# A change to a kernel

A Trainium2 kernel in raw Bass. Each change is traced through the code before it is run; then its result is given, and at the end why.

## The inputs

From the reference program:

~~~python
D_MODEL = 2048
BATCH = 1
SEQ = 256
DEPTH = 2
MLA_HEADS = 8
Q_LORA = 512
KV_LORA = 512
NOPE_DIM = 128
ROPE_DIM = 64
V_DIM = 128
ROPE_THETA = 10000.0
DIL_HEADS = 8
DIL_HEAD_DIM = 128
DIL_BRANCHES = ((128, 1), (512, 4), (2048, 16))
DIL_WIDTH = DIL_HEADS * DIL_HEAD_DIM
BLK = 128
IN_COLS = Q_LORA + KV_LORA + ROPE_DIM + 3 * DIL_WIDTH
MIX_WIDTH = MLA_HEADS * V_DIM + DIL_WIDTH
S5_GROUP = 16
S5_GROUPS = D_MODEL // S5_GROUP
S5_STATE = 64
FFN_HIDDEN = -(-8 * D_MODEL // (3 * 256)) * 256
PLE_DIM = 256
DEEPNORM_ALPHA = (2.0 * DEPTH) ** 0.25
DEEPNORM_BETA = (8.0 * DEPTH) ** -0.25
NEG = -1e30
kernel_name = 'hybrid_mla_dilated_s5_block'
~~~

The reference program's inputs, by name, type and shape:

~~~text
x: float32 [1, 256, 2048]
p: float32 [2, 1, 256, 256]
positions: int32 [1, 256]
attn_w_in: float32 [1, 2048, 4160]
mla_q_norm: float32 [1, 512]
mla_w_q_b: float32 [1, 512, 1536]
mla_kv_norm: float32 [1, 512]
mla_w_kv_b: float32 [1, 512, 2048]
attn_w_out: float32 [1, 2048, 2048]
s5_a_re: float32 [1, 128, 64]
s5_a_im: float32 [1, 128, 64]
s5_log_dt: float32 [1, 128]
s5_b_re: float32 [1, 128, 64, 16]
s5_b_im: float32 [1, 128, 64, 16]
s5_c_re: float32 [1, 128, 16, 64]
s5_c_im: float32 [1, 128, 16, 64]
s5_d: float32 [1, 2048]
s5_w_glu: float32 [1, 2048, 4096]
ln1_g: float32 [2, 2048]
ln1_b: float32 [2, 2048]
ffn_w_in: float32 [2, 2048, 11264]
ffn_w_out: float32 [2, 5632, 2048]
ple_w: float32 [2, 256, 2048]
ple_gate_w: float32 [2, 2048, 2048]
ln2_g: float32 [2, 2048]
ln2_b: float32 [2, 2048]
~~~

## The kernel

This version passes the check below. Parts that the changes do not touch are left out, as marked.

~~~python
from contextlib import ExitStack
import numpy as np
import concourse.bass as bass
from concourse import mybir
F32 = mybir.dt.float32
F32R = mybir.dt.float32r
I32 = mybir.dt.int32
ALU = mybir.AluOpType
ACT = mybir.ActivationFunctionType
AX_X = mybir.AxisListType.X
P = 128
TOK = 256
TT = TOK // P
D = 2048
KT = D // P
WB = 512
RING = 4
LAT = 512
HEADS = 8
HD = 128
ROPE = 64
HALF = ROPE // 2
FFN = 5632
FA, FB = 12, 10
# ... lines 25 to 30 left out
GROUP = 16
PAIRS = D // GROUP // 2
SUB = 4
SLOTS = TOK // SUB
PW = 2 * GROUP
ROUND = 12582912.0
PHASES = {}
_c = _b = 0
for _name, _n, _per in [("win", 8, 8), ("kpe", 1, 8), ("qb", 3, 2), ("kvb", 4, 2), ("wout", 4, 8),
                        ("ple0", 4, 1), ("gate0", 4, 8), ("inA0", FA, 8), ("outA0", 4, FA), ("inB0", FB, 8), ("outB0", 4, FB),
                        ("glu", 8, 8),
                        ("ple1", 4, 1), ("gate1", 4, 8), ("inA1", FA, 8), ("outA1", 4, FA), ("inB1", FB, 8), ("outB1", 4, FB)]:
    PHASES[_name] = (_n, _per, _c, _b)
    _c += _n * _per
    _b += _n if not _name.startswith("ple") else 0
def lin(const, coef=0, i=None):
    return const if i is None else i * coef + const
# ... lines 48 to 57 left out
def build(nc, t, out):
    KB = 1024
    base = 16512
    with ExitStack() as ctx:
        def at(name, shape, kb, dt=F32):
            return nc.alloc_sbuf_tensor_at(name, shape, dt, offset=base + int(kb * KB))
        def sem(name):
            return ctx.enter_context(nc.semaphore(name))
# ... lines 66 to 68 left out
        XH = at("x_hi", [P, KT, TOK], 48, F32R)
        XL = at("x_lo", [P, KT, TOK], 64, F32R)
        RES = at("res", [P, TT, D], 80)
# ... lines 72 to 80 left out
        QP = at("q_pe", [P, HEADS // 2, TOK], 144)
        KP = at("k_pe", [P, TOK], 148)
        KN = at("k_nope", [P, HEADS, TOK], 152)
        VM = at("v_mla", [P, TT, HEADS * HD], 160)
        STG = at("stage", [P, 2, TT, WB], 168)
        SM = at("s_masked", [P, 2, 3 * P], 176)
        PR = at("probs", [P, 2, 3 * P], 179)
        PT = at("probs_t", [P, 2, 3 * P], 182)
        NG = at("norm_gain", [P, 2 * LAT], 185)
# ... lines 90 to 99 stand in the diff
        BR = at("s5_bt_raw", [P, 8, 2, PW], 177)
        BT = at("s5_bt", [P, 8, 2, PW], 179)
        BX = at("s5_bt_tmp", [P, 8, PW], 181)
        DG = at("s5_skip", [P, KT, PW], 182)
        KTAB = at("s5_k", [P, KT, SUB, PW], 184)
        PW_T = at("s5_pow", [P, 18, PAIRS], 192.5)
        KK = at("s5_toeplitz", [P, PAIRS, P], 48)
        H4 = at("h_steps", [SLOTS, PAIRS, SUB, PW], 112)
        HQ = [at(f"h_quarter{n}", [SLOTS, SUB, WB], kb) for n, kb in enumerate((192.5, 176))]
# ... lines 109 to 113 left out
        TS = [at(f"s5_table{n}", [P, 4, 2, P], kb) for n, kb in enumerate(slot_kb)]
# ... lines 115 to 130 left out
        PS = ctx.enter_context(nc.psum_tensor("ps", [P, 8, WB], F32))
        A = PS[:, 0:4, :].rearrange("p (a t) n -> p a t n", t=TT)
        TP = PS[:, 4:6, :].rearrange("p a (k n) -> p a k n", k=2)
        Y = PS[:, 6:8, :]
        coef_dram = nc.dram_tensor("s5_coef_dram", (PAIRS, SUB * 2 * P), F32, kind="Internal").ap()
        e_dram = nc.dram_tensor("s5_e_dram", (KT, P, 4 * 2 * P), F32, kind="Internal").ap()
        c_dram = nc.dram_tensor("s5_c_dram", (KT, P, 4 * 2 * P), F32, kind="Internal").ap()
# ... lines 138 to 141 left out
        raw_full = [sem(f"raw_full{s}") for s in range(RING)]
        hi_ready, lo_ready, w_used = sem("hi_ready"), sem("lo_ready"), sem("w_used")
        x_in = [sem(f"x_in{n}") for n in range(4)]
        bias_in = sem("bias_in")
        ident_in, p_in, p1_in, const_in, gb_in, late_in = sem("ident_in"), sem("p_in"), sem("p1_in"), sem("const_in"), sem("gb_in"), sem("late_in")
        acc_free = sem("acc_free")
        turn_done = sem("turn_done")
        turn_hi = sem("turn_hi")
        turned = sem("turned")
        staged = sem("staged")
        v_step = sem("v_step")
        sq_sum = sem("sq_sum")
        trig = sem("trig")
        s_done, s_masked, nmax, p_exp, p_ready = sem("s_done"), sem("s_masked"), sem("nmax"), sem("p_exp"), sem("p_ready")
        p_turned, pt_ready, pv_done, mix_hi, mix_ready = sem("p_turned"), sem("pt_ready"), sem("pv_done"), sem("mix_hi"), sem("mix_ready")
        ln_quarter = sem("ln_quarter")
        ln_scalars = sem("ln_scalars")
        ln_act, ln_pool = sem("ln_act"), sem("ln_pool")
        ple_ready, gate_act, silu_done, hid_ready = sem("ple_ready"), sem("gate_act"), sem("silu_done"), sem("hid_ready")
# ... lines 161 to 168 stand in the diff
        scan = [sem("scan_low"), sem("scan_high")]
        y_done, z_half, z_act, z_turned, z_hi, z_split = sem("y_done"), sem("z_half"), sem("z_act"), sem("z_turned"), sem("z_hi"), sem("z_split")
        stored = sem("stored")
        TG = {}
        n = 0
        for name, count in [("x", 8), ("p0", 1), ("lat", 4), ("qk", 8), ("kpe", 1), ("qn", 4), ("qp", 2), ("kn", 4),
                            ("ln10", 8), ("hid0", FA + FB), ("p1", 1), ("ln11", 8),
                            ("hid1", FA + FB)]:
# ... lines 177 to 191 left out
        def _(sp):
            xv = t["x"].rearrange("(t p) n -> p t n", p=P)
            def load_x(q4):
                cols = slice(WB * q4, WB * (q4 + 1))
                sp.dma_start(RES[:, :, cols], xv[:, :, cols]).then_inc(x_in[q4], 16)
            load_x(0)
            load_x(1)
            def load(w, local, c, coef, i, width):
                if c >= RING:
                    sp.wait_ge(lo_ready, lin(c - RING + 1, coef, i))
                src = w[bass.ds(lin(local, coef, i), 1)].rearrange("a p (k n) -> (a p) k n", k=2)
                sp.dma_start(RAW[:, c % RING, :, 0:width], src).then_inc(raw_full[c % RING], 16)
            def phase(name, weight, width=WB, first=0):
                nb, per, c0, _ = PHASES[name]
                w, total = t[weight], nb * per
                if c0 == 0:
                    for j in range(first):
                        load(w, j, j, 0, None, width)
                        if j < 2:
                            load_x(2 + j)
                if (total - first) % RING:
                    for j in range(first, total):
                        load(w, j, c0 + j, 0, None, width)
                elif total - first == RING:
                    for j in range(first, total):
                        load(w, j, c0 + j, 0, None, width)
                else:
                    with sp.Fori(0, (total - first) // RING) as i:
                        for j in range(RING):
                            load(w, first + j, c0 + first + j, RING, i, width)
            def s5_loads():
                def glu_chunks(first, last):
                    for j in range(first, last):
                        load(t["w_glu"], j, PHASES["glu"][2] + j, 0, None, WB)
                glu_chunks(0, RING)
                def input_table(tile):
# ... lines 228 to 234 stand in the diff
                    input_table(tile)
                glu_chunks(RING, 2 * RING - 1)
                sp.wait_ge(w_used, PHASES["glu"][2])
                for q4 in range(4):
                    quarter_normed(sp, 4 + q4 + 1)
                    if q4 >= 2:
                        sp.wait_ge(h4_split, q4 - 1)
                    cols = slice(WB * q4, WB * (q4 + 1))
                    for q in range(TT):
                        sp.dma_start(HQ[q4 % 2][32 * q:32 * q + 32, :, :], RES[:, q, cols]).then_inc(h4_in[q4 % 2], 16)
                glu_chunks(2 * RING - 1, 2 * RING)
                sp.wait_ge(h4_split, 4)
                for tile in range(4, KT):
                    if tile >= 6:
                        sp.wait_ge(e_done, tile - 5)
                    input_table(tile)
                for n in range(KT):
                    if n < 6:
                        sp.wait_ge(e_done, KT)
                    elif n == 6:
                        sp.wait_ge(e_turned, KT)
                    elif n >= 10:
                        sp.wait_ge(y_done, n - 9)
                    sp.dma_start(TS[n % 10][:], c_dram[n].rearrange("p (a c n) -> p a c n", a=4, c=2)).then_inc(ts_in[n % 10], 16)
            phase("win", "w_in", first=RING)
# ... lines 260 to 263 left out
            for layer in range(LAYERS):
                if layer:
                    s5_loads()
                    phase("glu", "w_glu", first=2 * RING)
# ... lines 268 to 270 left out
            for q4 in range(4):
                quarter_normed(sp, 12 + q4 + 1)
                cols = slice(WB * q4, WB * (q4 + 1))
                sp.dma_start(ov[:, :, cols], RES[:, :, cols]).then_inc(stored, 16)
            sp.wait_ge(stored, 64)
        @block.tensor
        def _(pe):
            def chunk(c, coef, i, hi, lo, kt, depth, acc, width=WB):
                pe.wait_ge(lo_ready, lin(c + 1, coef, i))
                s = c % RING
                for k in range(2):
                    for q in range(TT):
                        cols = slice(q * P, (q + 1) * P)
                        o = A[:, acc, q, 0:width]
# ... lines 285 to 288 left out
                last.then_inc(w_used, 1)
            def acc_ready(b, coef=0, i=None):
                if b >= 2:
                    pe.wait_ge(acc_free, lin(b - 1, coef, i))
            def turn(g, src, col, coef=0, i=None):
                if g >= 2:
                    pe.wait_ge(turned, lin(g - 1, coef, i))
# ... lines 296 to 308 left out
            for b in range(8):
                acc_ready(b0 + b)
                for j in range(per):
# ... lines 312 to 319 left out
                    if j == 3 and 1 <= b <= 6:
                        pe.wait_ge(staged, b)
                        first = TG["lat"] + 2 * (b - 1) if b <= 2 else TG["qk"] + 2 * (b - 3)
# ... lines 323 to 328 left out
            QB, KVB = PHASES["qb"], PHASES["kvb"]
# ... lines 330 to 342 left out
            for b in range(7):
                acc_ready(QB[3] + b)
                for j in range(2):
                    row = 2 * j
                    part = slice(0, 4) if b < 3 else slice(4, 8)
# ... lines 348 to 368 left out
            def turn_probs(h):
# ... lines 370 to 372 left out
                for n_, s in enumerate([0, 1, 2]):
                    last = pe.transpose(Y[:, h % 2, n_ * P:(n_ + 1) * P], PR[:, h % 2, s * P:(s + 1) * P], ID[:])
                last.then_inc(p_turned, 1)
            def values(h):
# ... lines 377 to 380 left out
                d = slice((h % HEADS) * HD, (h % HEADS + 1) * HD)
                pe.matmul(A[:, 1, h % 2, 0:TOK], v[:, 0, d], PT[:, h % 2, 0:TOK], start=True, stop=False)
                pe.matmul(A[:, 1, h % 2, P:TOK], v[:, 1, d], PT[:, h % 2, TOK:3 * P], start=False,
# ... lines 384 to 393 left out
            for b in range(4):
                if b:
                    acc_ready(b0 + b)
                for j in range(per):
                    if b == 0:
                        pe.wait_ge(mix_ready, 16 if j == 7 else 2 * j + 2)
                    chunk(c0 + per * b + j, 0, None, XH, XL, 2 * j, KT, (b0 + b) % 2)
            def feed_forward(layer):
# ... lines 402 to 411 left out
                for b in range(4):
# ... lines 413 to 415 left out
                    for j in range(per):
# ... lines 417 to 420 left out
                                turn(g0 + j + 1, RES[:], 256 * (j + 1))
                            pe.wait_ge(turned, g0 + j + 1)
                        chunk(c0 + per * b + j, 0, None, XH, XL, 2 * j, KT, (b0 + b) % 2)
                if layer == 0:
                    pe.wait_ge(tab_ready, 1)
                    for n_ in range(8):
                        pe.transpose(Y[:, 0, n_ * PAIRS:(n_ + 1) * PAIRS], S5[:, 8 + n_, :], ID[0:PAIRS, 0:PAIRS])
                    for n_ in range(2):
# ... lines 429 to 435 stand in the diff
                    for a in range(8):
                        o = Y[32 * (a % 4):32 * (a % 4) + 32, it % 2, P * (a // 4):P * (a // 4 + 1)]
                        for ri in range(2):
                            last = pe.matmul(o, BT[:, a, ri, :], CO[:, ri, a, 0:SUB, :], start=(ri == 0), stop=(ri == 1))
                    last.then_inc(k_done, 1)
                def hidden_turn(b, coef=0, i=None):
                    done = (FA + FB) * layer + b
                    pe.wait_ge(hid_ready, lin(done + 1, coef, i))
                    turn(TG[f"hid{layer}"] + b, GT[:, 1], 0, coef, i)
                for part, n_in, first in (("A", FA, 0), ("B", FB, FA)):
                    _, per, c0, b0 = PHASES[f"in{part}{layer}"]
                    def inner(k, i):
                        acc_ready(b0 + k, 2, i)
                        for j in range(per):
# ... lines 450 to 457 stand in the diff
                        acc_ready(b0 + b)
                        for j in range(per):
                            if b == 0 and j == per - 1:
                                pe.wait_ge(turned, TG[f"hid{layer}"] + first + n_in)
                            elif b == 0 and j == 0:
                                pe.wait_ge(turned, TG[f"hid{layer}"] + first + n_in - 1)
# ... lines 464 to 473 stand in the diff
            pe.wait_ge(k_out, 2 * 8)
            for n_ in range(8):
                if n_ % 2 == 0:
                    pe.wait_ge(h4_split, n_ // 2 + 1)
                for a in range(8):
                    last = pe.transpose(PS[:, n_, a * SLOTS:(a + 1) * SLOTS],
                                        H4[:, 8 * n_ + a].rearrange("p s c -> p (s c)"), ID[0:SLOTS, 0:SLOTS])
                last.then_inc(u_turned, 1)
            pe.wait_ge(u_ready, 8)
            for m in range(KT + 1):
                if m < KT:
# ... lines 485 to 493 left out
                if m >= 1:
# ... lines 495 to 498 left out
                    elif tile >= 12:
# ... lines 500 to 508 left out
            pe.wait_ge(kk_in, 16 * 16)
# ... lines 510 to 526 left out
            def turn_z(b):
                pe.wait_ge(z_act, b + 1)
                for half in range(2):
                    rows = slice(SLOTS * half, SLOTS * (half + 1))
                    for s in range(SUB):
# ... lines 532 to 560 left out
        def _(act):
# ... lines 562 to 569 left out
            def hi(c, coef=0, i=None, width=WB):
                s = c % RING
                act.wait_ge(raw_full[s], lin(16 * (c // RING + 1), 16 * coef // RING, i))
                if c >= RING:
                    act.wait_ge(w_used, lin(c - RING + 1, coef, i))
                act.activation(WH[:, s, :, 0:width], RAW[:, s, :, 0:width], ACT.Copy).then_inc(hi_ready, 1)
            def hi_turned(g, dst, coef=0, i=None):
                act.wait_ge(turn_done, lin(g + 1, coef, i))
                act.activation(dst, TP[:, g % 2], ACT.Copy).then_inc(turn_hi, 1)
            def end(name, b, coef=0, i=None):
                _, per, c0, _ = PHASES[name]
                act.wait_ge(w_used, lin(c0 + per * (b + 1), per * coef, i))
            _, _, c0, b0 = PHASES["win"]
            def stage(m, name, b, parity):
# ... lines 584 to 586 left out
                act.activation(STG[:, m % 2], A[:, parity], ACT.Copy).then_inc(staged, 1)
            def win_end(b):
# ... lines 589 to 597 left out
                elif b < 6:
                    act.wait_ge(turn_done, TG["lat"] + 2 * (b - 1))
                    act.activation(STG[:, b % 2], A[:, b % 2], ACT.Copy).then_inc(staged, 1)
                else:
                    act.activation(VD[:, :, (b - 6) * WB:(b - 5) * WB], A[:, b % 2], ACT.Copy).then_inc(acc_free, 1)
# ... lines 603 to 624 left out
            QB, KVB = PHASES["qb"], PHASES["kvb"]
            def up_end(m):
                b = m - 1
                act.wait_ge(w_used, QB[2] + 2 * (b + 1))
                if m in (1, 2, 4, 5):
# ... lines 630 to 634 left out
                    act.activation(STG[:, m % 2], A[:, (QB[3] + b) % 2], ACT.Copy).then_inc(staged, 1)
# ... lines 636 to 659 left out
            def mix_high(h):
                act.wait_ge(pv_done, h + 1)
                act.activation(XH[:, h, :], A[:, 1, h % 2, 0:TOK], ACT.Copy).then_inc(mix_hi, 1)
# ... lines 663 to 673 left out
            def norm_part(n_):
                act.wait_ge(ln_scalars, n_ + 1)
                for q4 in range(1, 4):
                    part = RES[:, 1, WB * q4:WB * (q4 + 1)]
                    act.activation(part, part, ACT.Identity, bias=SC[:, 23:24], scale=SC[:, 17:18]).then_inc(ln_act, 1)
            def feed_forward(layer):
# ... lines 680 to 683 left out
                for b in range(4):
                    end(f"ple{layer}", b)
                    act.activation(PL[:, :, b * WB:(b + 1) * WB], A[:, (b0 + b) % 2], ACT.Copy).then_inc(ple_ready, 1)
# ... lines 687 to 707 left out
                def silu(b, coef=0, i=None):
                    part, k = ("A", b) if b < FA else ("B", b - FA)
                    end(f"in{part}{layer}", k, coef, i)
                    done = (FA + FB) * layer + b
                    if done:
                        act.wait_ge(hid_ready, lin(done, coef, i))
                    parity = (PHASES[f"in{part}{layer}"][3] + k) % 2
                    act.activation(GT[:, 0], A[:, parity, :, 0:256], ACT.Silu).then_inc(silu_done, 1)
# ... lines 716 to 775 left out
            def z_high(b):
                act.wait_ge(z_turned, b + 1)
                act.activation(XH[:, 2 * b:2 * b + 2, :].rearrange("p k (n s) -> p k s n", s=SUB),
                               PS[:, b, :].rearrange("p (k s n) -> p k s n", k=2, s=SUB), ACT.Copy).then_inc(z_hi, 1)
# ... lines 780 to 786 left out
            def glu_sigmoid(b, coef=0, i=None):
                end("glu", b, coef, i)
                act.wait_ge(acc_free, lin(b0 + b, coef, i))
                act.activation(GT[:, 0], A[:, (b0 + b) % 2, :, 256:512], ACT.Sigmoid).then_inc(gate_act, 1)
# ... lines 791 to 803 left out
        def _(dve):
            step = [0]
            def link(ins):
                ins.then_inc(v_step, 1)
                step[0] += 1
                dve.wait_ge(v_step, step[0])
            def lo(c, coef=0, i=None, width=WB):
                s = c % RING
                dve.wait_ge(hi_ready, lin(c + 1, coef, i))
                if c >= RING:
                    dve.wait_ge(w_used, lin(c - RING + 1, coef, i))
                dve.tensor_tensor(WL[:, s, :, 0:width], RAW[:, s, :, 0:width], WH[:, s, :, 0:width].bitcast(F32),
                                  ALU.subtract).then_inc(lo_ready, 1)
            hg = [0]
            def lo_turned(g, n_hi, hi_ap, lo_ap, coef=0, i=None):
                dve.wait_ge(turn_hi, lin(n_hi + 1, coef, i))
                dve.tensor_tensor(lo_ap, TP[:, g % 2], hi_ap.bitcast(F32), ALU.subtract).then_inc(turned, 1)
            def whole_turned(g, dst, src=None):
                dve.wait_ge(turn_done, g + 1)
                dve.tensor_copy(dst, TP[:, g % 2] if src is None else src).then_inc(turned, 1)
            def end(name, b, coef=0, i=None):
                _, per, c0, _ = PHASES[name]
                dve.wait_ge(w_used, lin(c0 + per * (b + 1), per * coef, i))
# ... lines 827 to 905 left out
            QB = PHASES["qb"]
# ... lines 907 to 915 left out
            for b in range(7):
                lo(QB[2] + 2 * b)
                lo(QB[2] + 2 * b + 1)
                if b == 0:
                    end("kpe", 0)
                    src = A[:, PHASES["kpe"][3] % 2, :, 0:ROPE].rearrange("p t (h c n) -> p t h c n", h=1, c=2)
# ... lines 922 to 930 left out
                if b == 3:
                    end("qb", 2)
                    dve.wait_ge(turn_done, TG["qn"] + 2)
                    src = A[:, (QB[3] + 2) % 2].rearrange("p t (h c n) -> p t h c n", h=HEADS, c=2)
# ... lines 935 to 942 left out
            def mask_and_max(h):
# ... lines 944 to 950 left out
                dve.tensor_tensor(SM[:, h % 2], A[:, 0, h % 2, 0:3 * P], bias, ALU.add).then_inc(s_masked, 1)
# ... lines 952 to 966 left out
            def mix_low(h):
                dve.wait_ge(mix_hi, h + 1)
                dve.tensor_tensor(XL[:, h, :], A[:, 1, h % 2, 0:TOK], XH[:, h, :].bitcast(F32),
                                  ALU.subtract).then_inc(mix_ready, 1)
# ... lines 971 to 1018 left out
            def feed_forward(layer):
# ... lines 1020 to 1050 left out
                def hidden(b, coef=0, i=None):
                    part, k = ("A", b) if b < FA else ("B", b - FA)
                    bb = PHASES[f"in{part}{layer}"][3] + k
                    done = (FA + FB) * layer + b
                    dve.wait_ge(silu_done, lin(done + 1, coef, i))
                    dve.wait_ge(turn_done, lin(TG[f"hid{layer}"] + b, coef, i))
                    dve.tensor_tensor(GT[:, 1], A[:, bb % 2, :, 256:512], GT[:, 0],
                                      ALU.mult).then_inc(hid_ready, 1)
                def hidden_free(b, coef=0, i=None):
                    part, k = ("A", b) if b < FA else ("B", b - FA)
                    done = (FA + FB) * layer + b
                    dve.wait_ge(hid_ready, lin(done + 1, coef, i))
                    dve.nop().then_inc(acc_free, 1)
                def hidden_lo(b, coef=0, i=None):
                    k = b if b < FA else b - FA
                    rows = bass.ds(lin(2 * k, 2 * coef, i), 2)
                    lo_turned(TG[f"hid{layer}"] + b, HG[f"hid{layer}"] + b, HH[:, rows, :],
                              HL[:, rows, :], coef, i)
                def out_end(part, b, stats):
                    bb = PHASES[f"out{part}{layer}"][3] + b
                    end(f"out{part}{layer}", b)
                    cols = slice(WB * b, WB * (b + 1))
                    dve.tensor_tensor(RES[:, :, cols], A[:, bb % 2], RES[:, :, cols], ALU.add).then_inc(acc_free, 1)
# ... lines 1074 to 1079 left out
                def transition():
                    dve.wait_ge(ab_turned, 1)
                    dve.wait_ge(tab_ready, 2)
                    pw = Y[:, 0, :].rearrange("p (k c n) -> p k c n", k=SUB, c=2)
                    re, im = pw[:, :, 0, :], pw[:, :, 1, :]
                    cf = Y[:, 1, 0:2 * PAIRS].rearrange("p (c n) -> p c n", c=2)
                    dve.memset(PW_T[:, 0, :], 1.0)
                    dve.memset(PW_T[:, 1, :], 0.0)
                    dve.memset(PW_T[:, 2, :], -1.0).then_inc(ab_ready, 1)
                    dve.tensor_copy(PW_T[:, 3:15:3, :], re).then_inc(ab_ready, 1)
                    dve.tensor_scalar(PW_T[:, 4:15:3, :], im, -1.0, None, ALU.mult).then_inc(ab_ready, 1)
                    dve.tensor_scalar(PW_T[:, 5:15:3, :], re, -1.0, None, ALU.mult).then_inc(ab_ready, 1)
                    dve.tensor_copy(PW_T[:, 15:17, :], cf).then_inc(ab_ready, 1)
                    dve.tensor_scalar(PW_T[:, 17, :], cf[:, 1, :], -1.0, None, ALU.mult).then_inc(ab_ready, 1)
                    dve.tensor_copy(AB[:, 0:4:3, :], re[:, SUB - 1, :].unsqueeze(1).broadcast_to([P, 2, PAIRS])).then_inc(ab_ready, 1)
                    dve.tensor_copy(AB[:, 2, :], im[:, SUB - 1, :]).then_inc(ab_ready, 1)
                    dve.tensor_scalar(AB[:, 1, :], im[:, SUB - 1, :], -1.0, None, ALU.mult).then_inc(ab_ready, 1)
                    dve.wait_ge(ab_ready, 9)
                def response_out(it):
# ... lines 1099 to 1111 stand in the diff
                                    if layer == 0:
                                        transition()
                                else:
                                    out_end("A", 3, False)
                            if k > 0 and j == 4:
                                hidden(first + k - 1, 2, i)
                            if k > 0 and j == 5:
# ... lines 1119 to 1126 stand in the diff
                        for j in range(per):
                            lo(c0 + per * b + j)
                            if b == 0 and j == 4:
                                hidden(first + n_in - 1)
                            if b == 0 and j == 5:
                                hidden_free(first + n_in - 1)
                            if b == 0 and j == 7:
# ... lines 1134 to 1141 stand in the diff
                        lo(nxt + j)
                out_end("B", 3, True)
                norm_scalars(4)
                if nxt is not None:
                    lo(nxt + RING - 1)
            def start_ple(layer, chunk_range):
                for b in chunk_range:
                    lo(PHASES[f"ple{layer}"][2] + b)
# ... lines 1150 to 1166 left out
            part = [GTf[:, 512 + 128 * h:512 + 128 * h + 2 * half].rearrange("p (c n) -> p c n", c=2) for h in range(2)]
            def scan_op(h, n_, k, per=0, i=None):
                done = 3 * k + n_
                if done > 0:
                    dve.wait_ge(scan[h], lin(done, 3 * per, i))
                m = slice(half * h, half * (h + 1))
                x, y = (ST[:, bass.ds(lin(k + d, per, i), 1)].rearrange("p a c n -> p (a c) n")[:, :, m] for d in (1, 2))
                if n_ == 0:
                    ins = dve.tensor_tensor(prod[h], abar[:, :, :, m], x.unsqueeze(1).broadcast_to([P, 2, 2, half]), ALU.mult)
                elif n_ == 1:
                    ins = dve.tensor_tensor(part[h], prod[h][:, :, 0, :], prod[h][:, :, 1, :], ALU.add)
                else:
                    ins = dve.tensor_tensor(y, y, part[h], ALU.add)
                ins.then_inc(scan[h], 1)
# ... lines 1181 to 1199 left out
            for b in range(8):
                dve.wait_ge(z_hi, b + 1)
                hi_ap = XH[:, 2 * b:2 * b + 2, :].bitcast(F32).rearrange("p k (n s) -> p k s n", s=SUB)
                dve.tensor_tensor(XL[:, 2 * b:2 * b + 2, :].rearrange("p k (n s) -> p k s n", s=SUB),
                                  PS[:, b, :].rearrange("p (k s n) -> p k s n", k=2, s=SUB), hi_ap,
                                  ALU.subtract).then_inc(z_split, 1)
            c0, b0 = PHASES["glu"][2:]
            def glu_end(b, coef=0, i=None):
                dve.wait_ge(gate_act, lin(4 + b + 1, coef, i))
                dve.tensor_tensor(GT[:, 1], A[:, (b0 + b) % 2, :, 0:256], GT[:, 0], ALU.mult).then_inc(glu_step, 1)
                dve.wait_ge(glu_step, lin(2 * b + 1, 2 * coef, i))
                cols = RES[:, :, bass.ds(lin(256 * b, 256 * coef, i), 256)]
                dve.scalar_tensor_tensor(cols, cols, ALPHA, GT[:, 1], ALU.mult, ALU.add).then_inc(acc_free, 1)
                dve.wait_ge(acc_free, lin(b0 + b + 1, coef, i))
# ... lines 1214 to 1235 left out
        def _(pool):
            count = [0]
            def link(ins):
                ins.then_inc(tab, 1)
# ... lines 1240 to 1245 left out
            def norm_part(n_):
                pool.wait_ge(gb_in, 32 * (n_ + 1))
                for q4 in range(1, 4):
                    pool.wait_ge(ln_act, 3 * (n_ - 1) + q4)
                    cols = slice(WB * q4, WB * (q4 + 1))
                    part = RES[:, 1, cols]
                    link(pool.tensor_tensor(part, part, GB[:, 0, cols], ALU.mult))
                    pool.tensor_tensor(part, part, GB[:, 1, cols], ALU.add).then_inc(ln_pool, 1)
            pool.wait_ge(w_used, PHASES["wout"][2])
            pool.dma_start(B2[:], t["dil_bias"][:, 2:HEADS]).then_inc(bias_in, 16)
            pool.wait_ge(w_used, PHASES["wout"][2] + 8)
# ... lines 1257 to 1263 left out
            def tt(o, a, b, op):
                link(pool.tensor_tensor(o, a, b, op))
# ... lines 1266 to 1319 left out
            link(pool.tensor_copy(LDT2.rearrange("r (s n) -> r s n", s=2),
                                  S5[:, 18, 0:2].unsqueeze(2).broadcast_to([64, 2, 64])))
# ... lines 1322 to 1328 left out
            def product(o, a, b):
                tt(T0, a[0], b[0], ALU.mult)
                tt(T1, a[1], b[1], ALU.mult)
                tt(o[0], T0, T1, ALU.subtract)
# ... lines 1333 to 1351 left out
            tt(coef[3][0], T0, INV, ALU.mult)
            tt(T0, power[1][1], ARE, ALU.mult)
            tt(T1, T3, AIM, ALU.mult)
            tt(T0, T0, T1, ALU.subtract)
            tt(coef[3][1], T0, INV, ALU.mult)
            for k in (2, 1, 0):
                product(coef[k], coef[3], power[3 - k])
            pool.sem_inc(tab_ready, 1)
# ... lines 1360 to 1431 stand in the diff
            pool.wait_ge(k_out, 2 * 8)
            for s in range(SUB):
                for r in range(4):
                    pool.dma_start(KK[PW * s:PW * (s + 1), r::4, PW * s:P],
                                   KTAB[PW * r:PW * (r + 1), :, 0:SUB - s, :].rearrange("p k s n -> p k (s n)")).then_inc(kk_in, 16)
            norm_part(1)
            pool.wait_ge(y_done, KT)
            pool.dma_start(PK[:], t["p"][1].rearrange("(t p) n -> p t n", p=P)).then_inc(p1_in, 16)
# ... lines 1440 to 1444 left out
def chunks(w, cols):
    parts = []
    for ranges in cols:
        b = np.concatenate([w[:, a:e] for a, e in ranges], axis=1)
        r, n = b.shape
        parts.append(b.reshape(r // 256, 2, 128, n).transpose(0, 2, 1, 3).reshape(r // 256, 128, 2 * n))
    return np.ascontiguousarray(np.concatenate(parts, axis=0))
def kernel(**inputs):
# ... lines 1453 to 1472 left out
    for l in range(LAYERS):
        arr[f"w_ple{l}"] = chunks(a["ple_w"][l], four)
        arr[f"w_gate{l}"] = chunks(a["ple_gate_w"][l], four)
        for part, first, n in (("A", 0, FA), ("B", FA, FB)):
            arr[f"w_in{part}{l}"] = chunks(a["ffn_w_in"][l], [[(256 * b, 256 * (b + 1)), (FFN + 256 * b, FFN + 256 * (b + 1))]
                                                              for b in range(first, first + n)])
            arr[f"w_out{part}{l}"] = chunks(a["ffn_w_out"][l][256 * first:256 * (first + n)], four)
# ... lines 1480 to 1486 left out
    b4 = np.zeros((SUB, 2, GROUP, PAIRS, 2, 2, 64), a["s5_b_re"].dtype)
    c = np.zeros((2, 64, PAIRS, 2, 2, GROUP), a["s5_c_re"].dtype)
    bt = np.zeros((2, 64, PAIRS, 2, 2, GROUP), a["s5_b_re"].dtype)
    for n, k in enumerate(("re", "im")):
# ... lines 1491 to 1520 left out
~~~

## The check

Each version is built for the chip and then run in the instruction-level simulator with its race detector on. The run must end, and the outputs must be finite and agree with the reference within bounds. A version can fail by a data race, a semaphore race, a deadlock, NaN or inf, wrong values, a read of memory that it has not written, or a refusal by the build. The simulator fills memory that was never written with NaN and refuses most reads of bytes that still belong to an earlier tile.

## Change 1, to the kernel above

~~~diff
--- before.py
+++ after.py
@@ -90,10 +90,9 @@
         CS = at("cos_sin", [P, 2, TT, HALF], 189)
         AT = at("angle_tmp", [P, 4, TT, HALF], 190)
         S5 = at("s5_small", [PAIRS, 32, P], 144)
-        EC = [at(f"s5_coef{n}", [P, 4, 2, P], 160 + 8 * n) for n in range(2)]
-        EB = [at(f"s5_b{n}", [P, 4, 2, P], 164 + 8 * n) for n in range(2)]
-        ET = at("s5_e_tmp", [P, 4, P], 176)
-        EO = at("s5_e", [P, 4, 2, P], 178)
+        EC = [at(f"s5_coef{n}", [P, 4, 2, P], 96 + 8 * n) for n in range(2)]
+        EB = [at(f"s5_b{n}", [P, 4, 2, P], 100 + 8 * n) for n in range(2)]
+        EO = [at(f"s5_e{n}", [P, 4, 2, P], kb) for n, kb in enumerate((202, 160))]
         CO = at("s5_c_pow", [P, 2, 8, SUB + 1, PW], 160)
         CR = at("s5_c", [P, 8, 2, PW], 170)
         CT = at("s5_c_tmp", [P, 8, SUB + 1, PW], 172)
@@ -161,8 +160,9 @@
         glu_step = sem("glu_step")
         tab, tab_ready, coef_out, ab_turned, ab_ready = sem("tab"), sem("tab_ready"), sem("coef_out"), sem("ab_turned"), sem("ab_ready")
         e_raw = [sem("e_raw0"), sem("e_raw1")]
-        e_stored, c_raw, c_stored = sem("e_stored"), sem("c_raw"), sem("c_stored")
-        k_input, k_done, k_out, kk_zero, kk_in = sem("k_input"), sem("k_done"), sem("k_out"), sem("kk_zero"), sem("kk_in")
+        e_stored, e_free, e_step = [sem("e_stored0"), sem("e_stored1")], [sem("e_free0"), sem("e_free1")], sem("e_step")
+        c_raw, bt_raw, skip_in, c_stored, c_step, bt_step = sem("c_raw"), sem("bt_raw"), sem("skip_in"), sem("c_stored"), sem("c_step"), sem("bt_step")
+        k_done, k_out, kk_zero, kk_in = sem("k_done"), sem("k_out"), sem("kk_zero"), sem("kk_in")
         h4_in, h4_split, u_turned, u_ready, slot_zero = [sem("h4_in0"), sem("h4_in1")], sem("h4_split"), sem("u_turned"), sem("u_ready"), sem("slot_zero")
         ts_in = [sem(f"ts_in{n}") for n in range(10)]
         e_done, e_mid, e_turned, e_out_act, e_out_dve = sem("e_done"), sem("e_mid"), sem("e_turned"), sem("e_out_act"), sem("e_out_dve")
@@ -228,7 +228,8 @@
                     sp.dma_start(TS[tile % 6][:], e_dram[tile].rearrange("p (a c n) -> p a c n", a=4, c=2)).then_inc(ts_in[tile % 6], 16)
                 for tile in range(4):
                     if tile == 0:
-                        sp.wait_ge(e_stored, 16 * 16)
+                        sp.wait_ge(e_stored[0], 16 * 11)
+                        sp.wait_ge(e_stored[1], 16 * 5)
                         sp.wait_ge(k_done, 8)
                         sp.wait_ge(c_stored, 4 * 16 * 8)
                         sp.wait_ge(k_out, 2 * 8)
@@ -429,7 +430,8 @@
                         last = pe.transpose(Y[:, 1, n_ * PAIRS:(n_ + 1) * PAIRS], S5[:, 6 + n_, :], ID[0:PAIRS, 0:PAIRS])
                     last.then_inc(ab_turned, 1)
                 def response(it):
-                    pe.wait_ge(k_input, it + 1)
+                    pe.wait_ge(c_step, 6 * (it + 1))
+                    pe.wait_ge(bt_step, 6 * (it + 1))
                     pe.wait_ge(ab_ready, 9)
                     if it >= 2:
                         pe.wait_ge(k_out, 2 * (it - 1))
@@ -450,8 +452,8 @@
                             chunk(c0 + per * k + j, 2 * per, i, XH, XL, 2 * j, KT, (b0 + k) % 2)
                             if j == 3 and k > 0:
                                 hidden_turn(first + k - 1, 2, i)
-                        if layer == 0 and k == n_in - 1:
-                            response(0 if part == "A" else 5)
+                        if layer == 0 and part == "B" and k == n_in - 1:
+                            response(4)
                     blocks(pe, n_in, inner)
                     _, per, c0, b0 = PHASES[f"out{part}{layer}"]
                     for b in range(4):
@@ -464,10 +466,8 @@
                             chunk(c0 + per * b + j, 0, None, HH, HL, 2 * j, 2 * n_in, (b0 + b) % 2)
                             if b == 0 and j == 3:
                                 hidden_turn(first + n_in - 1)
-                            if layer == 0 and part == "B" and j == 2 and b in (1, 2):
-                                response(5 + b)
-                        if layer == 0 and part == "A":
-                            response(1 + b)
+                        if layer == 0 and (part == "A" or b < 3):
+                            response(b if part == "A" else 5 + b)
             feed_forward(0)
             pe.wait_ge(acc_free, PHASES["outB0"][3] + 4)
             pe.wait_ge(turned, TG["p1"])
@@ -1099,13 +1099,149 @@
                     dve.wait_ge(k_done, it + 1)
                     y = Y[:, it % 2, 0:TOK].rearrange("p (k s c) -> p k s c", k=2, s=SUB)
                     dst = KTAB[:, 2 * it:2 * it + 2, :, :]
+                    dve.wait_ge(skip_in, 16)
                     dve.tensor_tensor(dst[:, :, 0, :], y[:, :, 0, :], DG[:, 2 * it:2 * it + 2, :], ALU.add).then_inc(k_out, 1)
                     dve.tensor_copy(dst[:, :, 1:SUB, :], y[:, :, 1:SUB, :]).then_inc(k_out, 1)
+                def input_matrix(n, j, tile, coef=0, i=None):
+                    cr, ci, br, bi = EC[n][:, :, 0], EC[n][:, :, 1], EB[n][:, :, 0], EB[n][:, :, 1]
+                    e = 0 if tile >= 10 else n
+                    er, ei = EO[e][:, :, 0], EO[e][:, :, 1]
+                    load = tile // 2 + 1 if tile < 11 else tile - 5 if tile < 15 else 7
+                    store = tile // 2 + 1 if tile < 11 else tile - 4
+                    per_ = coef // 2 if tile < 11 else coef
+                    if j == 0:
+                        dve.wait_ge(e_raw[n], lin(80 * load, 80 * per_, i))
+                        dve.wait_ge(e_free[e], lin(store, per_, i))
+                        dve.tensor_tensor(ei, cr, bi, ALU.mult).then_inc(e_step, 1)
+                    elif j == 1:
+                        dve.tensor_tensor(er, cr, br, ALU.mult).then_inc(e_step, 1)
+                    elif j == 2:
+                        dve.wait_ge(e_step, lin(6 * tile + 2, 6 * coef, i))
+                        dve.tensor_tensor(cr, ci, br, ALU.mult).then_inc(e_step, 1)
+                    elif j == 3:
+                        dve.wait_ge(e_step, lin(6 * tile + 3, 6 * coef, i))
+                        dve.tensor_tensor(ei, ei, cr, ALU.add).then_inc(e_step, 1)
+                    elif j == 5:
+                        dve.wait_ge(e_step, lin(6 * tile + 4, 6 * coef, i))
+                        dve.tensor_tensor(cr, ci, bi, ALU.mult).then_inc(e_step, 1)
+                    elif j == 6:
+                        dve.wait_ge(e_step, lin(6 * tile + 5, 6 * coef, i))
+                        dve.tensor_tensor(er, er, cr, ALU.subtract).then_inc(e_step, 1)
+                def power_operands(it):
+                    shape = [P, 8, SUB + 1, PW]
+                    pairs = slice(8 * it, 8 * it + 8)
+                    re, nim, nre = (PW_T[:, k:15:3, pairs].rearrange("p k a -> p a k").unsqueeze(3).broadcast_to(shape) for k in range(3))
+                    cr, ci = (CR[:, :, k, :].unsqueeze(2).broadcast_to(shape) for k in range(2))
+                    return re, nim, nre, cr, ci
+                def output_power(it, n):
+                    re, nim, nre, cr, ci = power_operands(it)
+                    if 6 * it + n:
+                        dve.wait_ge(c_step, 6 * it + n)
+                    if n == 0:
+                        dve.wait_ge(c_raw, 16 * (it + 1))
+                        ins = dve.tensor_tensor(CT[:], cr, re, ALU.mult)
+                    elif n == 1:
+                        if it:
+                            dve.wait_ge(k_done, it)
+                            dve.wait_ge(c_stored, 4 * 16 * it)
+                        else:
+                            dve.wait_ge(e_free[1], 6)
+                        ins = dve.tensor_tensor(CO[:, 0], ci, nim, ALU.mult)
+                    elif n == 2:
+                        ins = dve.tensor_tensor(CO[:, 0], CT[:], CO[:, 0], ALU.add)
+                    elif n == 3:
+                        ins = dve.tensor_tensor(CT[:], cr, nim, ALU.mult)
+                    elif n == 4:
+                        ins = dve.tensor_tensor(CO[:, 1], ci, nre, ALU.mult)
+                    else:
+                        ins = dve.tensor_tensor(CO[:, 1], CT[:], CO[:, 1], ALU.add)
+                    ins.then_inc(c_step, 1)
+                def response_input(it, n):
+                    pairs = slice(8 * it, 8 * it + 8)
+                    kr, ki, nki = (PW_T[:, k, pairs].unsqueeze(2).broadcast_to([P, 8, PW]) for k in (15, 16, 17))
+                    if 6 * it + n:
+                        dve.wait_ge(bt_step, 6 * it + n)
+                    if n == 0:
+                        dve.wait_ge(bt_raw, 16 * (it + 1))
+                        ins = dve.tensor_tensor(BX[:], BR[:, :, 0], kr, ALU.mult)
+                    elif n == 1:
+                        if it:
+                            dve.wait_ge(k_done, it)
+                        ins = dve.tensor_tensor(BT[:, :, 0], BR[:, :, 1], nki, ALU.mult)
+                    elif n == 2:
+                        ins = dve.tensor_tensor(BT[:, :, 0], BX[:], BT[:, :, 0], ALU.add)
+                    elif n == 3:
+                        ins = dve.tensor_tensor(BX[:], BR[:, :, 0], ki, ALU.mult)
+                    elif n == 4:
+                        ins = dve.tensor_tensor(BT[:, :, 1], BR[:, :, 1], kr, ALU.mult)
+                    else:
+                        ins = dve.tensor_tensor(BT[:, :, 1], BX[:], BT[:, :, 1], ALU.add)
+                    ins.then_inc(bt_step, 1)
+                def output_matrix(it, j):
+                    if j == 1:
+                        output_power(it, 0)
+                    elif j == 2:
+                        response_input(it, 0)
+                    elif j == 3:
+                        output_power(it, 1)
+                        if it and it != 4:
+                            response_out(it - 1)
+                    elif j == 4:
+                        response_input(it, 1)
+                    elif j == 5:
+                        output_power(it, 2)
+                    elif j == 6:
+                        output_power(it, 3)
+                    elif j == 7:
+                        output_power(it, 4)
+                        response_input(it, 2)
+                    elif j == 8:
+                        output_power(it, 5)
+                        response_input(it, 3)
+                    elif j == 9:
+                        response_input(it, 4)
+                        response_input(it, 5)
+                def output_matrix_early(it, j):
+                    if j == 1:
+                        output_power(it, 0)
+                    elif j == 3:
+                        output_power(it, 1)
+                        response_out(it - 1)
+                    elif j == 5:
+                        output_power(it, 2)
+                        output_power(it, 3)
+                    elif j == 6:
+                        output_power(it, 4)
+                    elif j == 7:
+                        output_power(it, 5)
+                def output_matrix_late(it, j):
+                    if j == 1:
+                        response_input(it, 0)
+                        response_input(it, 1)
+                    elif j == 2:
+                        response_input(it, 2)
+                    elif j == 3:
+                        response_input(it, 3)
+                    elif j == 5:
+                        response_input(it, 4)
+                    elif j == 6:
+                        response_input(it, 5)
                 for part, n_in, first in (("A", FA, 0), ("B", FB, FA)):
                     _, per, c0, _ = PHASES[f"in{part}{layer}"]
                     def inner(k, i):
                         for j in range(per):
                             lo(c0 + per * k + j, 2 * per, i)
+                            if layer == 0 and part == "A" and 1 <= k <= 2:
+                                input_matrix(k - 1, j, k - 1, 2, i)
+                            if layer == 0 and part == "A" and k == n_in - 1:
+                                input_matrix(0, j, 10)
+                            if layer == 0 and part == "B" and k == 0:
+                                output_matrix_early(4, j)
+                            if layer == 0 and part == "B" and k == 1:
+                                input_matrix(1, j, 11, 1, i)
+                            if layer == 0 and part == "B" and k == n_in - 1:
+                                input_matrix(0, j, 15)
+                                output_matrix_late(4, j)
                             if k == 0 and j == 4:
                                 if part == "A":
                                     gate_end(3)
@@ -1119,8 +1255,6 @@
                                 hidden_free(first + k - 1, 2, i)
                             if k > 0 and j == 7:
                                 hidden_lo(first + k - 1, 2, i)
-                            if k == 0 and j == 7 and part == "B" and layer == 0:
-                                response_out(4)
                     blocks(dve, n_in, inner)
                     nb, per, c0, _ = PHASES[f"out{part}{layer}"]
                     for b in range(nb):
@@ -1134,8 +1268,10 @@
                                 hidden_lo(first + n_in - 1)
                             if b and j == 4:
                                 out_end(part, b - 1, part == "B")
-                            if j == 6 and layer == 0 and (part == "A" or b < 3):
-                                response_out(b if part == "A" else 5 + b)
+                            if layer == 0 and (part == "A" or b < 3):
+                                output_matrix(b if part == "A" else 5 + b, j)
+                            if layer == 0 and part == "B" and j == 6 and b in (0, 3):
+                                response_out(4 if b == 0 else 7)
                 nxt = PHASES["glu"][2] if layer == 0 else None
                 if nxt is not None:
                     for j in range(RING - 1):
@@ -1360,72 +1496,71 @@
             pool.dma_start(coef_dram, S5[:, 0:8, :].rearrange("r k n -> r (k n)")).then_inc(coef_out, 16)
             pool.wait_ge(coef_out, 16)
             pool.sem_inc(tab_ready, 1)
-            pool.wait_ge(w_used, PHASES["inA0"][2] + 8)
-            n_raw = [0, 0]
-            def load_input(tile):
+            def load_input(tile, n):
                 for s in range(SUB):
                     src = coef_dram[4 * tile:4 * tile + 4, 2 * P * s:2 * P * (s + 1)].partition_broadcast(PW)
-                    pool.dma_start(EC[tile % 2][PW * s:PW * (s + 1)].rearrange("p a c n -> p a (c n)"), src).then_inc(e_raw[tile % 2], 16)
-                pool.dma_start(EB[tile % 2][:], t["s5_b"][:, 4 * tile:4 * tile + 4]).then_inc(e_raw[tile % 2], 16)
-            def input_matrices(first, last):
-                load_input(first)
-                for tile in range(first, last):
-                    if tile + 1 < last:
-                        load_input(tile + 1)
-                    pool.wait_ge(e_raw[tile % 2], 5 * 16 * (tile // 2 + 1))
-                    ec, eb = EC[tile % 2], EB[tile % 2]
-                    cr, ci, br, bi = ec[:, :, 0], ec[:, :, 1], eb[:, :, 0], eb[:, :, 1]
-                    tt(ET[:], cr, br, ALU.mult)
-                    if tile:
-                        pool.wait_ge(e_stored, 16 * tile)
-                    tt(EO[:, :, 0], ci, bi, ALU.mult)
-                    tt(EO[:, :, 0], ET[:], EO[:, :, 0], ALU.subtract)
-                    tt(ET[:], cr, bi, ALU.mult)
-                    tt(EO[:, :, 1], ci, br, ALU.mult)
-                    tt(EO[:, :, 1], ET[:], EO[:, :, 1], ALU.add)
-                    pool.dma_start(e_dram[tile], EO[:].rearrange("p a c n -> p (a c n)")).then_inc(e_stored, 16)
-                pool.wait_ge(e_stored, 16 * last)
-            def output_matrices(it):
-                pairs = slice(8 * it, 8 * it + 8)
+                    pool.dma_start(EC[n][PW * s:PW * (s + 1)].rearrange("p a c n -> p a (c n)"), src).then_inc(e_raw[n], 16)
+                pool.dma_start(EB[n][:], t["s5_b"][:, 4 * tile:4 * tile + 4]).then_inc(e_raw[n], 16)
+            def store_input(tile):
+                e = 0 if tile >= 10 else tile % 2
+                pool.wait_ge(e_step, 6 * (tile + 1))
+                pool.dma_start(e_dram[tile], EO[e][:].rearrange("p a c n -> p (a c n)")).then_inc(e_stored[e], 16)
+            def free_input(tile):
+                e = 0 if tile >= 10 else tile % 2
+                pool.wait_ge(e_stored[e], 16 * (tile // 2 + 1 if tile < 11 else tile - 4))
+                pool.sem_inc(e_free[e], 1)
+            def load_power(it):
                 if it:
-                    pool.wait_ge(k_done, it)
-                    pool.wait_ge(c_stored, 4 * 16 * it)
-                pool.dma_start(CR[:], t["s5_c"][:, pairs]).then_inc(c_raw, 16)
-                pool.dma_start(BR[:], t["s5_bt"][:, pairs]).then_inc(c_raw, 16)
-                if it == 0:
-                    pool.dma_start(DG[:], t["s5_skip"]).then_inc(c_raw, 16)
-                pool.wait_ge(c_raw, 16 * (2 * it + 3))
-                shape = [P, 8, SUB + 1, PW]
-                re, nim, nre = (PW_T[:, k:15:3, pairs].rearrange("p k a -> p a k").unsqueeze(3).broadcast_to(shape) for k in range(3))
-                cr, ci = (CR[:, :, k, :].unsqueeze(2).broadcast_to(shape) for k in range(2))
-                tt(CT[:], cr, re, ALU.mult)
-                tt(CO[:, 0], ci, nim, ALU.mult)
-                tt(CO[:, 0], CT[:], CO[:, 0], ALU.add)
-                tt(CT[:], cr, nim, ALU.mult)
-                tt(CO[:, 1], ci, nre, ALU.mult)
-                tt(CO[:, 1], CT[:], CO[:, 1], ALU.add)
-                kr, ki, nki = (PW_T[:, k, pairs].unsqueeze(2).broadcast_to([P, 8, PW]) for k in (15, 16, 17))
-                tt(BX[:], BR[:, :, 0], kr, ALU.mult)
-                tt(BT[:, :, 0], BR[:, :, 1], nki, ALU.mult)
-                tt(BT[:, :, 0], BX[:], BT[:, :, 0], ALU.add)
-                tt(BX[:], BR[:, :, 0], ki, ALU.mult)
-                tt(BT[:, :, 1], BR[:, :, 1], kr, ALU.mult)
-                tt(BT[:, :, 1], BX[:], BT[:, :, 1], ALU.add)
-                pool.sem_inc(k_input, 1)
+                    pool.wait_ge(c_step, 6 * (it - 1) + 5)
+                pool.dma_start(CR[:], t["s5_c"][:, 8 * it:8 * it + 8]).then_inc(c_raw, 16)
+            def load_response(it):
+                if it:
+                    pool.wait_ge(bt_step, 6 * (it - 1) + 5)
+                pool.dma_start(BR[:], t["s5_bt"][:, 8 * it:8 * it + 8]).then_inc(bt_raw, 16)
+            def store_output(it):
+                pool.wait_ge(c_step, 6 * (it + 1))
                 for k in range(2):
                     for c in range(2):
                         dst = c_dram[2 * it + k].rearrange("p (a c n) -> p a c n", a=4, c=2)[:, :, c, :]
                         pool.dma_start(dst, CO[:, c, 4 * k:4 * k + 4, 1:, :].rearrange("p a s n -> p a (s n)")).then_inc(c_stored, 16)
             pool.wait_ge(ln_quarter, 4)
+            pool.sem_inc(e_free[0], 1)
+            pool.sem_inc(e_free[1], 1)
+            load_input(0, 0)
+            load_input(1, 1)
+            pool.wait_ge(w_used, PHASES["inA0"][2] + 8)
+            load_power(0)
+            load_response(0)
+            pool.dma_start(DG[:], t["s5_skip"]).then_inc(skip_in, 16)
+            for tile in range(11):
+                store_input(tile)
+                if tile < 9:
+                    load_input(tile + 2, tile % 2)
+                elif tile == 9:
+                    load_input(11, 1)
+                else:
+                    load_input(15, 0)
+                free_input(tile)
+            for it in range(4):
+                load_power(it + 1)
+                store_output(it)
+                load_response(it + 1)
+            load_power(5)
+            store_output(4)
+            for tile in range(11, 15):
+                store_input(tile)
+                if tile < 14:
+                    load_input(tile + 1, 1)
+                free_input(tile)
+            load_response(5)
+            store_input(15)
             load_gb(1)
-            input_matrices(0, 12)
-            for it in range(5):
-                output_matrices(it)
-            pool.wait_ge(k_done, 5)
-            pool.wait_ge(c_stored, 5 * 4 * 16)
-            input_matrices(12, KT)
             for it in range(5, 8):
-                output_matrices(it)
+                if it < 7:
+                    load_power(it + 1)
+                store_output(it)
+                if it < 7:
+                    load_response(it + 1)
             pool.wait_ge(w_used, PHASES["outB0"][2] + 1)
             pool.memset(KK[:], 0.0).then_inc(kk_zero, 1)
             pool.wait_ge(kk_zero, 1)
~~~

### Trace

1. The diff, hunk by hunk.
 - Buffers: EC/EB move to 96..112 KB, ET goes, EO becomes two 4 KB buffers at 202 and 160.
 - Semaphores: e_stored splits in two. e_free, e_step, bt_raw, skip_in, c_step and bt_step are new; k_input goes.
 - SP: the wait before input tables becomes e_stored[0] >= 176 and e_stored[1] >= 80.
 - PE: response(it) waits on c_step and bt_step. Its calls move to the ends of outA0 b=0..3, inB0 k=9 and outB0 b=0..2.
 - DVE: new input_matrix, output_power, response_input, output_matrix (and early, late). The inner loops call them, and the response_out(4) at inB0 k=0 goes.
 - DVE out blocks: output_matrix(b or 5+b, j), plus response_out at j=6 of outB0 for b in (0, 3).
 - Pool: arithmetic is replaced by loads, stores and frees, and load_gb(1) moves later.

2. EC/EB placement. EC[0] 96..100, EB[0] 100..104, EC[1] 104..108, EB[1] 108..112, next to RES (80..96) and H4 (112). The lines declaring what else lies at 96..112 are left out. The loads follow `pool.wait_ge(ln_quarter, 4)`, the wait that formerly preceded load_gb(1), and load_gb(1) now comes after store_input(15), at e_step >= 96, when every EC/EB read is over. This fits a gain buffer there, but printed lines do not decide it. EO[0] ends at 16512 + 206*1024 = 227456 bytes, below 229376. Its neighbours are left out too.

3. Do the load counts agree? EC[0] takes tiles 0,2,4,6,8,10,15; EC[1] takes 1,3,5,7,9,11,12,13,14. The formula gives tile 0 load 1, tile 10 load 6, tile 11 load 6, tile 14 load 9, tile 15 load 7: each is that buffer's ordinal. Each load is five DMAs, 80 increments. Reloads follow store_input of the last reader. Closed.

4. Do frees and stores agree? EO[0] holds 0,2,4,6,8,10..15, which is 11 stores; EO[1] holds five. Tile 10 waits e_free[0] >= 6 (1 initial + 5). Tile 11 waits 7, tile 15 waits 11 = 1 + 10 frees. SP's 16*11 and 16*5 match.

5. Is input_matrix ordered inside? Increments fall at j = 0,1,2,3,5,6, six a tile. Overwriting cr at j=2 waits 6t+2, after both reads of cr; j=3 waits 6t+3; j=5 waits 6t+4; j=6 waits 6t+5. The result is cr*br - ci*bi and cr*bi + ci*br, as before. The helper blocks is left out. With k=1,2 repeated at coefficient 2, part A covers tiles 0..9 and then 10; part B covers 11..14 and then 15. Consistent.

6. CO (160..170) overlies EO[1] (160..164). output_power(0, 1) does `dve.wait_ge(e_free[1], 6)`: one initial and five frees, so the last store out of EO[1] has landed. For later it it waits k_done >= it and c_stored >= 64*it, four DMAs of 16 per it. CR reload waits c_step 6(it-1)+5, after n=4's last read of CR; BR likewise through bt_step. These suspicions close.

7. Can the early and late halves of it=4 deadlock? load_power(4) comes in Pool's loop at it=3, after c_step 23. load_response(4) follows after bt_step 23. store_output(4) needs c_step 30, reached in inB0 k=0, before tile 11 is stored. load_response(5) needs bt_step 29, reached at k=9. DVE's tile 15 needs EC[0], loaded after tile 10. No cycle appears.

8. Now the response_out calls, with all k_out increments. Each call increments k_out twice. output_matrix has `output_power(it, 1)` then `if it and it != 4: response_out(it - 1)` at j=3.
 - outA0 b=0: none. b=1: 0. b=2: 1. b=3: 2. k_out = 6.
 - inB0 k=0, output_matrix_early(4, 3): response_out(3). k_out = 8.
 - outB0 b=0, j=3, it=5: 5 is nonzero and not 4, so response_out(4). k_out = 10.
 - outB0 b=0, j=6: `response_out(4 if b == 0 else 7)` gives response_out(4) again. k_out = 12.
 - outB0 b=1, j=3: 5, k_out = 14. b=2, j=3: 6, k_out = 16.
 - outB0 b=3, j=6: 7, k_out = 18.
 output_matrix is never called with it=4, so its exclusion removes no call and index 4 runs twice.

9. Does the duplicate harm the PE's reuse of Y? response(7) waits k_out >= 12, now met before response_out(5). It also waits c_step >= 48, whose increments DVE issues in outB0 b=2 after response_out(5) in b=1. The Trainium skill (VectorE in the PSUM page) calls the VectorE queue strict FIFO, and c_step's own chain of waits spans that interval. This site is therefore not the strongest failure. The second response_out(4) itself recomputes the same values.

10. Who relies on k_out >= 16 as "all eight written"? Pool: `pool.wait_ge(k_out, 2 * 8)`, then DMAs reading `KTAB[PW * r:PW * (r + 1), :, 0:SUB - s, :]`, all 16 tiles. Tiles 14 and 15 are written only by response_out(7), which is the pair of increments 17 and 18. The wait passes after response_out(6). Does any other Pool wait cover it?
 - store_output(7) waits c_step >= 48, met at outB0 b=2, j=8.
 - `pool.wait_ge(w_used, PHASES["outB0"][2] + 1)` needs only the first chunk of outB0.
 - kk_zero covers Pool's own memset.
 None reaches b=3, j=6. The KTAB reads of tiles 14 and 15 are thus unordered with DVE's `tensor_tensor(dst[:, :, 0, :], ...)` and `tensor_copy(dst[:, :, 1:SUB, :], ...)`.

11. Timing also favours a real overlap: about eight chunks lie between b=2, j=8 and b=3, j=6, and the four stores of store_output(7) and a KK memset of 8192 elements per partition are about all that Pool must do meanwhile. KK would take stale bytes for the last tiles. The PE's own k_out wait is backed by acc_free of outB0 b=3, since out_end("B", 3) follows response_out(7) on DVE.

12. Weighing. The buffer counts close, while unseen placements stay open. The doubled response_out(4) leaves k_out two ahead on every schedule, so the KTAB read by Pool's DMAs has no ordering with the last response_out. The detector should report that as a data race. Without a report, the result would be wrong Toeplitz entries, finite or NaN. All increments of k_out come from one engine in order, so a semaphore race is less apt. The forecast is a data race on KTAB.

Verdict before the run: it fails with a data race (chance of passing: 4 in 100).

### Result

The version read memory that it had not written, or went out of bounds.

~~~text
RuntimeError: Attempt to read data for sbuf tensor s5_k_89 (id: 46) accessed memory that's partially uninitialized
~~~

## Trying a fix

Steps 8 and 10 found this fault. s5_k in the message is KTAB; its uninitialized part is tiles 14 and 15, which Pool's DMAs read at k_out 16. The guard `it != 4` must exclude 5, since response_out(4) already stands at j == 6 of outB0 b=0.

~~~diff
--- before.py
+++ after.py
@@ -1185,5 +1185,5 @@
                     elif j == 3:
                         output_power(it, 1)
-                        if it and it != 4:
+                        if it and it != 5:
                             response_out(it - 1)
                     elif j == 4:
~~~

Indices 0 to 7 now run once each, so k_out reaches 16 only with response_out(7), and the waits of Pool, SP and PE cover all of KTAB. At j == 6 response_out(4) follows output_power(5, 1), which already waited k_done >= 5, and response(6) waits k_out >= 10, so Y keeps its order and no cycle arises. What remains is the unseen placement at 96 to 112 and at 202, where a hidden overlap could still show. Chance of passing: 90 in 100.

The patched version passed the check.

The run confirms that the one-word guard change removes the unwritten read, and the build and check pass; the patched version was not run on a chip. It cures the fault: eight calls give 16 increments, the last pair from `response_out(7)`. It gives up no part of the change; index 4 now runs only at j == 6 instead of first at j == 3. Dropping the b == 0 call at j == 6 instead would leave the same eight calls.

## Why change 1 failed

The deciding rule comes from the code: a wait that stands for "all written" must have a threshold that the count cannot reach before the last producer has signalled. Here the extra call let the count reach 16 one call too early. Before the change, `response_out` ran eight times, index 4 at inB0 k=0 and the others in the out blocks, so the wait passed only after the last of them. A chip could be harmed too, since no other printed wait orders the read and KK can take stale bytes (not run).

The trace in hindsight. The cause was reached in steps 8 and 10; the false step is 12: "The detector should report that as a data race."

Step 11 had shown that about eight chunks of DVE work still lie ahead while Pool has little left to do. The last two tiles have no other printed writer, so a read that arrives early meets bytes not yet written as part of `KTAB`, which the check refuses by itself. Step 11 instead spoke of "stale bytes", and step 12 of wrong entries, "finite or NaN", without applying the check's refusal of a read of unwritten memory. Whether unordered accesses or unwritten bytes are reported first depends on which side runs first; step 11's own timing pointed to the read.

The placements that steps 2 and 12 left open did no harm in the check: the patched version keeps them all and passed.

Step 9 leaned on the strict FIFO queue beside the chain of `c_step` waits. The Trainium skill (VectorE: DVE Perf Modes) reports stale reads between two consecutive VectorE instructions with no semaphore between them, so FIFO order alone would not order such a pair; in step 9 it is the PE that waits, on the `c_step` increment of a later VectorE instruction, and the point closes.

To carry over. When calls that increment a counting semaphore are moved among loops, list every call with its index and running total against each threshold. If a wait passes early, ask whether the late producer is the buffer's first writer, because the failure may then be an unwritten read rather than a race.
